# A change to a kernel

A Trainium2 kernel in raw Bass for eight cores. Each change is traced through the code before it is run; then its result is given, and at the end why.

## The inputs

From the reference program:

~~~python
D_MODEL = 1024
BATCH = 1
SEQ = 1024
DEPTH = 1
N_HEADS = 16
HEAD_DIM = 64
MIX_WIDTH = N_HEADS * HEAD_DIM
N_MIXERS = 2
SB_Q_BLOCK = 128
MOBA_BLOCK = 256
MOBA_TOPK = 3
MOBA_Q_CHUNK = 32
REL_BUCKETS = 32
REL_MAX_DIST = 128
LN_EPS = 1e-5
DEEPNORM_ALPHA = (2.0 * DEPTH) ** 0.25
DEEPNORM_BETA = (8.0 * DEPTH) ** -0.25
NEG_INF = -1e30
kernel_name = "hybrid_stickbreak_moba_deepnorm"
_drawn_inputs = setup_inputs
def setup_inputs(seed: int = 0) -> dict:
    key = jax.random.key(seed)
    kx, kin, kout, kg, kb, kr = jax.random.split(key, 6)
    x = jax.random.normal(kx, (BATCH, SEQ, D_MODEL), jnp.float32)
    w_in = jax.random.normal(kin, (DEPTH, D_MODEL, 4 * MIX_WIDTH), jnp.float32) * D_MODEL ** -0.5
    w_out = (jax.random.normal(kout, (DEPTH, MIX_WIDTH, D_MODEL), jnp.float32)
             * MIX_WIDTH ** -0.5 * DEEPNORM_BETA)
    ln_g = 1.0 + 0.02 * jax.random.normal(kg, (DEPTH, D_MODEL), jnp.float32)
    ln_b = 0.02 * jax.random.normal(kb, (DEPTH, D_MODEL), jnp.float32)
    rel_table = 0.2 * jax.random.normal(kr, (REL_BUCKETS, N_HEADS), jnp.float32)
    return {"x": x, "w_in": w_in, "w_out": w_out, "ln_g": ln_g, "ln_b": ln_b,
            "rel_table": rel_table}
def setup_inputs(seed=0):
    import zlib
    import numpy as np
    out = dict(_drawn_inputs(seed))
    spreads = {}
    factors = {}
    for name, (base, spread) in spreads.items():
        noise = np.random.default_rng([zlib.crc32(name.encode()), seed]).standard_normal(out[name].shape)
        drawn = base * np.exp(spread * noise) if base else spread * noise
        out[name] = __import__('jax').numpy.asarray(drawn.astype(out[name].dtype))
    for name, factor in factors.items():
        out[name] = (out[name] * factor).astype(out[name].dtype)
    return out
~~~

## The kernel

This version passes the check below. Parts that the changes do not touch are left out, as marked.

~~~python
from contextlib import ExitStack
import concourse.bass as bass
from concourse import mybir
F32 = mybir.dt.float32
F32R = mybir.dt.float32r
BF16 = mybir.dt.bfloat16
ALU = mybir.AluOpType
ACT = mybir.ActivationFunctionType
CORES = 8
P = 128
SEQ = 1024
DM = 1024
HEAD = 64
PAIRS = DM // (2 * HEAD)
KT = DM // P
ROWS = SEQ // CORES
LATE = ROWS // 2
HALF = SEQ // 2
QH = HALF // P
# ... lines 20 to 29 stand in the diff
PIECE_STARTS = (0, 2, 4)
PIECES = tuple(slice(a * P, b * P) for a, b in zip(PIECE_STARTS, (*PIECE_STARTS[1:], KT)))
PIECE_AFTER = {1: 1, 3: 2}
FIRST_ORDER = ((0, 0), (1, 0), (0, 1), (1, 1), (0, 2), (1, 2), (0, 3), (1, 3), (0, 4), (0, 5), (1, 4), (0, 6), (1, 5),
               (0, 7), (1, 6), (1, 7))
HALVES = (0, 1)
SAME_WEIGHTS = (0, 2, 1)
PROJ = (0, 1)
# ... lines 38 to 115 stand in the diff
        k_lo = sb("k_lo", [P, HALF], F32R)
        k_both = sb("k_both", [P, 2, HALF], F32R)
        q_diag = sb("q_diag", [P, 2, P], F32R)
# ... lines 119 to 126 stand in the diff
        wt1 = sb("wt1", [P, QH, 4, P], F32R)
        osum = sb("osum", [P, 2, ROWS])
        o_whole = sb("o_whole", [P, ROWS])
        gated = sb("gated", [P, ROWS])
        gated_hi = sb("gated_hi", [P, PAIRS, ROWS], F32R)
        gated_lo = sb("gated_lo", [P, PAIRS, ROWS], F32R)
        ident = sb("ident", [P, P])
        ident_r = sb("ident_r", [P, P], F32R)
        first = sb("first", [P, 1 + SEQ], BF16)
        stats = sb("stats", [P, 2, 6])
        moments = sb("moments", [P, 8])
# ... lines 138 to 152 stand in the diff
        x_lo_done = sem("x_lo_done")
        w_hi_done = [sem(f"w_hi_done_{n}") for n in ("qg", "k", "v")]
        w_split = [sem(f"w_split_{n}") for n in ("qg", "k", "v")]
        piece_split = sem("piece_split")
        cleared = sem("cleared")
        k_done = sem("k_done")
        v_done = sem("v_done")
        qg_done = sem("qg_done")
# ... lines 161 to 163 left out
        qg_split = sem("qg_split")
        k_hi_done = sem("k_hi_done")
        k_split = sem("k_split")
        v_hi_done = sem("v_hi_done")
        v_split = sem("v_split")
# ... lines 169 to 176 left out
        o_done = sem("o_done")
        o_moved = sem("o_moved")
        o_summed = sem("o_summed")
        o_added = sem("o_added")
        gated_parts = sem("gated_parts")
        gated_split = sem("gated_split")
        wo_hi_done = sem("wo_hi_done")
        wo_split = sem("wo_split")
        y_done = sem("y_done")
        res_hi_done = sem("res_hi_done")
        res_split = sem("res_split")
        chained = sem("chained")
        var_ready = sem("var_ready")
        root_done = sem("root_done")
        normed = sem("normed")
        stored = sem("stored")
# ... lines 193 to 222 stand in the diff
            engine.wait_ge(o_summed, 2 * p + 2)
            if p:
                engine.wait_ge(gated_parts, 2 * p)
            ops.tensor_tensor(o_whole[:, :], osum[:, 0, :], osum[:, 1, :], ALU.add).then_inc(o_added, 1)
            engine.wait_ge(o_added, p + 1)
            engine.wait_ge(qg_split, p + 1)
# ... lines 229 to 236 stand in the diff
        block = ctx.enter_context(nc.Block())
# ... lines 238 to 252 stand in the diff
                source = xT[n] if n < KT else xT_own
                sp.dma_start(x_raw[:, n % X_BUFS, :], source).then_inc(x_loaded[n % X_BUFS], 16)
            load_piece(0, 0)
            for h in HALVES:
                cols = slice(h * HALF, (h + 1) * HALF)
                sp.dma_start(x_raw[:, 0, cols], xT[0, :, cols]).then_inc(x0_loaded[h], 16)
            load_piece(1, 0)
# ... lines 260 to 292 stand in the diff
            sp.wait_ge(stored, 16 * len(STORES))
        @block.tensor
        def _(pe):
            def project_k(w_tiles, h, k, product, bank, last_product):
                w = w_tiles[product % 2][:, k * P:(k + 1) * P]
                x = (x_hi, x_hi, x_lo)[product][:, k, h * HALF:(h + 1) * HALF]
                last = k == KT - 1 and product == last_product
                mm = nc.tensor.matmul(ps[:, bank, :], w, x, start=(k == 0 and product == 0), stop=last)
                if last:
                    mm.then_inc(k_done, 1)
            def first_pairs():
                for p, k in FIRST_ORDER:
                    order = [(0, 0), (1, 0), (0, 1), (1, 1), (2, 0), (2, 1)] if k == 0 else (
                        [(product, h) for product in range(3) for h in HALVES])
                    for product, h in order:
                        if product == 0:
                            pe.wait_ge(x_hi_done, 1 + h if k == 0 else k + 2)
# ... lines 310 to 357 stand in the diff
                        x = (own_hi, own_hi, own_lo)[product][:, k, :]
                        w = (w_hi, w_lo, w_hi)[product][:, 2 * k * P:2 * (k + 1) * P]
                        last = k == KT - 1 and product == 2
                        mm = nc.tensor.matmul(ps[:, GB, 0:2 * P], x, w, start=(k == 0 and product == 0), stop=last)
                if piece == 1:
                    mm.then_inc(qg_done, 1)
            def turn_qg(p):
                if p == 0:
                    pe.wait_ge(consts_loaded, 32)
                else:
                    pe.wait_ge(qg_split, p)
# ... lines 369 to 371 left out
                mm.then_inc(qg_turned, 1)
            def scores(p, c):
                n = CHUNKS * p + c
                if c == 0:
                    pe.wait_ge(qg_split, p + 1)
                pe.wait_ge(k_split, n + 1)
# ... lines 378 to 389 left out
                mm.then_inc(z_done, 1)
            def turn(p, i):
                n = CHUNKS * p + i
                pe.wait_ge(w_ready, n + 1)
                if n >= 2:
                    pe.wait_ge(turned_split, n - 1)
                else:
                    pe.wait_ge(k_split, k_parts(1, n))
                for t in range(QH):
                    mm = nc.tensor.transpose(ps[:, turn_bank(p, i), t * P:(t + 1) * P], take[:, i, t * P:(t + 1) * P],
                                             ident[:, :])
                mm.then_inc(turned, 1)
# ... lines 402 to 423 stand in the diff
                for product in range(3):
                    g = (gated_hi, gated_hi, gated_lo)[product][:, e, :]
                    w = (wo_hi, wo_lo, wo_hi)[product][:, h, :]
                    last = e == OUT_ORDER[-1] and product == 2
                    mm = nc.tensor.matmul(ps[:, YB[h], :], g, w, start=(e == OUT_ORDER[0] and product == 0), stop=last)
                if last:
                    mm.then_inc(y_done, 1)
            def residual():
                pe.wait_ge(res_split, 1)
# ... lines 433 to 461 left out
        def _(act):
            def copy(dst, src):
                return nc.scalar.activation(dst, src, ACT.Copy)
            def x_high(n):
                act.wait_ge(x_loaded[n % X_BUFS], 16 * (n // X_BUFS + (1 if n % X_BUFS else 0)))
                dst = x_hi[:, n, :] if n < KT else own_hi[:, :, :].rearrange("p k q -> p (k q)")
# ... lines 468 to 484 stand in the diff
                    act.wait_ge(z_done, CHUNKS * p)
                bank = (TB if p == 1 else PROJ)[h]
                if h == 0:
                    copy(k_hi[:, :], ps[:, bank, :]).then_inc(k_hi_done, 1)
                else:
# ... lines 490 to 501 stand in the diff
                act.wait_ge(qg_done, p + 1)
                if p:
                    act.wait_ge(qg_turned, p)
                copy(qg[:, :], ps[:, GB, 0:2 * P]).then_inc(qg_copied, 1)
            def q_high(p):
                if p:
                    act.wait_ge(z_done, CHUNKS * p)
                    act.wait_ge(qg_split, p)
# ... lines 510 to 517 left out
                nc.scalar.activation(g_sig[:, :], ps[:, GB, 3 * P:4 * P], ACT.Sigmoid).then_inc(q_hi_done, 1)
            def sigmoids(p, c):
# ... lines 520 to 525 left out
                nc.scalar.activation(take[:, c, :], z, ACT.Sigmoid, scale=SCALE).then_inc(sigmoids_done, 1)
            def turned_high(p, i):
                act.wait_ge(turned, CHUNKS * p + i + 1)
                if p and i == 0:
                    act.wait_ge(o_done, 2 * p)
# ... lines 531 to 552 stand in the diff
            for h in HALVES:
                cols = slice(h * HALF, (h + 1) * HALF)
                act.wait_ge(x0_loaded[h], 16)
                copy(x_hi[:, 0, cols], x_raw[:, 0, cols]).then_inc(x_hi_done, 1)
            piece_high(1, 0)
# ... lines 558 to 567 stand in the diff
                elif step == "own":
# ... lines 569 to 580 stand in the diff
                    k_high(p, i)
                elif step == "v_read":
                    v_high(p, i)
                elif step == "turn_qg":
# ... lines 585 to 594 left out
        def _(dve):
            def x_low(n):
                dve.wait_ge(x_hi_done, n + 2)
                hi, lo = (x_hi[:, n, :], x_lo[:, n, :]) if n < KT else (
                    t[:, :, :].rearrange("p k q -> p (k q)") for t in (own_hi, own_lo))
                nc.vector.tensor_tensor(lo, x_raw[:, n % X_BUFS, :], hi.bitcast(F32),
                                        ALU.subtract).then_inc(x_lo_done, 1)
# ... lines 602 to 608 stand in the diff
                if h == 0:
                    dve.wait_ge(k_hi_done, CHUNKS * p + 1)
                    nc.vector.tensor_tensor(k_lo[:, :], ps[:, bank, :], k_hi[:, :].bitcast(F32),
                                            ALU.subtract).then_inc(k_split, 1)
                else:
                    for head in range(2):
                        dve.wait_ge(k_hi_done, CHUNKS * p + head + 2)
                        hi, lo = k_both[mine(head), head, :], k_both[mine(1 - head), head, :]
                        nc.vector.tensor_tensor(lo, ps[mine(head), bank, :], hi.bitcast(F32),
# ... lines 618 to 631 stand in the diff
                dve.wait_ge(sigmoids_done, n + 1)
                if n == 0:
                    dve.wait_ge(consts_loaded, 32)
                if c:
                    dve.wait_ge(carried, 2 * (p + 1))
                kept, at = keep[:, c, 0:HALF], first[:, 1 + HALF:]
                if c == 0:
                    kept, at = keep[:, 0, :], first[:, 0:1 + HALF]
                nc.vector.tensor_tensor_scan(kept, kept, at, 1.0 if c else 0.0, ALU.mult, ALU.max).then_inc(scanned, 1)
                dve.wait_ge(scanned, n + 1)
                if c == 0:
                    for head in range(2):
                        nc.vector.tensor_copy(keep[0:LATE, 1 + head, 0:1],
# ... lines 645 to 651 stand in the diff
            def turned_low(p, i):
                dve.wait_ge(turned_hi_done, CHUNKS * p + i + 1)
                hi, lo = turned_parts(i)
# ... lines 655 to 668 stand in the diff
            for h in HALVES:
                cols = slice(h * HALF, (h + 1) * HALF)
                dve.wait_ge(x_hi_done, h + 1)
                nc.vector.tensor_tensor(x_lo[:, 0, cols], x_raw[:, 0, cols], x_hi[:, 0, cols].bitcast(F32),
# ... lines 673 to 688 stand in the diff
                    x_low(KT)
                elif step == "k_read":
                    k_low(p, i)
                elif step == "turn_qg":
# ... lines 693 to 704 left out
            def chain(op, between=None):
# ... lines 706 to 709 left out
                dve.wait_ge(chained, steps[0])
# ... lines 711 to 717 left out
            dve.wait_ge(ln_loaded, 48)
# ... lines 719 to 729 left out
            chain(nc.vector.tensor_tensor(r, r, c, ALU.mult))
            for cols in STORES:
                nc.vector.scalar_tensor_tensor(y[:, cols], y[:, cols], r, ln_par[:, 1, cols], ALU.mult,
                                               ALU.add).then_inc(normed, 1)
# ... lines 734 to 750 stand in the diff
    import ml_dtypes
    import numpy as np
    from concourse.bass_utils import run_bass_kernel_spmd
    x, w_in, w_out = np.asarray(x), np.asarray(w_in), np.asarray(w_out)
    rows = x[0, ::-1]
    q, k, v, g = (w_in[0].reshape(KT, P, 4, PAIRS, P)[:, :, n].transpose(2, 1, 0, 3) for n in range(4))
    shared = {
# ... lines 758 to 764 stand in the diff
        "identity": np.eye(P, dtype=np.float32),
    }
    shared = {n: np.ascontiguousarray(a) for n, a in shared.items()}
    maps = []
    for core in range(CORES):
        own = rows[core::CORES]
# ... lines 771 to 773 left out
        first = np.concatenate([late, both], axis=1).astype(ml_dtypes.bfloat16)
# ... lines 775 to 791 left out
~~~

## The check

Each version is built for the chip and then run in the instruction-level simulator with its race detector on. The run must end, and the outputs must be finite and agree with the reference within bounds. A version can fail by a data race, a semaphore race, a deadlock, NaN or inf, wrong values, a read of memory that it has not written, or a refusal by the build. The simulator fills memory that was never written with NaN and refuses most reads of bytes that still belong to an earlier tile.

## Change 1, to the kernel above

~~~diff
--- before.py
+++ after.py
@@ -20,10 +20,11 @@
 SCALE = float(HEAD) ** -0.5
 ALPHA = 2.0 ** 0.25
 EPS = 1e-5
-QG_, K_, V_ = range(3)
-GROUP = 2
-GROUPS = PAIRS // GROUP
-V_COLS = GROUP * P
+QG_, K_, V_, WO_ = range(4)
+FIRST = 2
+V_PAIRS = 4
+GROUPS = PAIRS // V_PAIRS
+V_COLS = V_PAIRS * P
 W_COLS = (slice(0, 2 * DM), slice(2 * DM, 3 * DM), slice(3 * DM, 3 * DM + KT * V_COLS))
 W_SIZE = W_COLS[V_].stop
 UNITS = tuple(tuple(slice(a, a + DM) for a in range(whole.start, whole.stop, DM)) for whole in W_COLS)
@@ -38,78 +39,80 @@
 ZB = (2, 3)
 GB = 4
 TB = (5, 6)
-OB = (7, GB)
+OB = 7
 YB = PROJ
 X_BUFS = 4
 WARM_UP = 36
 CHUNKS = 3
-V_READS = KT // 2
+K_AFTER_TILES = {2: (0, 6), 5: (1, 2), 6: (1, 6)}
+TILES_AFTER_K = {(0, 0): 0, (1, 0): 4, (1, 4): 5}
+RAWS = 2
+SILUS = 3
 OUT_ORDER = tuple(range(PAIRS))
 STORES = (slice(0, HALF), slice(HALF, 3 * DM // 4), slice(3 * DM // 4, DM))
 def schedule():
-    steps = [("first", 0, 0), ("k_read", 0, 0), ("k_read", 0, 1), ("own", 0, 0), ("split_w", 0, (QG_, 0)),
-             ("split_w", 0, (QG_, 1)), ("split_w", 2, (K_, 0)), ("v", 0, 0), ("v", 0, 1), ("v_read", 0, 0),
-             ("v", 0, 2), ("qg", 0, 0), ("qg", 0, 1), ("v", 0, 3), ("turn_qg", 0, 0), ("v_read", 0, 1),
-             ("split_w", 1, (QG_, 0)), ("split_w", 1, (QG_, 1)), ("v", 0, 4), ("z", 0, 0), ("z", 0, 1), ("v", 0, 5),
-             ("v_read", 0, 2), ("z", 0, 2), ("k_read", 1, 0), ("k_read", 1, 1), ("qg", 1, 0), ("qg", 1, 1),
-             ("split_w", 2, (QG_, 0)), ("split_w", 2, (QG_, 1)), ("v", 0, 6), ("turn_qg", 1, 0), ("turn_w", 0, 0),
-             ("turn_read", 0, 0), ("v", 0, 7), ("v_read", 0, 3), ("turn_w", 0, 1), ("turn_read", 0, 1),
-             ("turn_w", 0, 2), ("turn_read", 0, 2), ("split_w", 1, (V_, 0)), ("split_w", 1, (V_, 1))]
-    steps += [("k", 2, (0, 0)), *values(0), ("gate", 0, 0), ("z", 1, 0), ("k", 2, (0, 1)), ("z", 1, 1), ("z", 1, 2),
-              ("qg", 2, 0), ("qg", 2, 1), ("split_w", 3, (QG_, 0)), ("split_w", 3, (QG_, 1)), ("k", 2, (1, 0)),
-              ("turn_qg", 2, 0), ("turn_w", 1, 0), ("turn_read", 1, 0), ("k_read", 2, 0), ("k", 2, (1, 1)),
-              ("k_read", 2, 1), ("turn_w", 1, 1), ("turn_read", 1, 1), ("turn_w", 1, 2), ("turn_read", 1, 2),
-              ("split_w", 3, (K_, 0)), ("z", 2, 0), ("v", 1, 0), *values(1), ("gate", 1, 0), ("z", 2, 1), ("z", 2, 2),
-              ("v", 1, 1), ("v_read", 1, 0), ("v", 1, 2), ("v", 1, 3), ("v_read", 1, 1)]
-    for p in range(3, PAIRS - 1):
-        o, g = p - 1, p // GROUP
-        next_qg = [("split_w", p + 1, (QG_, 0)), ("split_w", p + 1, (QG_, 1))]
-        next_k = [("split_w", p + 1, (K_, 0))]
-        if p % GROUP == 0:
-            steps += [("qg", p, 0), ("z", o, 1), ("qg", p, 1), ("z", o, 2)] + next_qg
-            steps += [("k", p, (0, 0)), ("k", p, (0, 1)), ("k_read", p, 0), ("turn_w", o, 0), ("turn_read", o, 0),
-                      ("turn_qg", p, 0), ("k", p, (1, 0)), ("turn_w", o, 1), ("turn_read", o, 1), ("turn_w", o, 2),
-                      ("turn_read", o, 2), ("k", p, (1, 1)), ("k_read", p, 1), *values(o), ("gate", o, 0)] + next_k
-            steps += [("z", p, 0), ("v", g, 0), ("z", p, 1), ("z", p, 2), ("v", g, 1), ("v_read", g, 0),
-                      ("v", g, 2), ("v", g, 3), ("v_read", g, 1)]
-        else:
-            steps += [("qg", p, 0), ("qg", p, 1)] + next_qg
-            steps += [("v", g, 4), ("turn_w", o, 0), ("turn_read", o, 0), ("v", g, 5), ("v_read", g, 2),
-                      ("turn_w", o, 1), ("turn_read", o, 1), ("turn_w", o, 2), ("turn_read", o, 2),
-                      ("turn_qg", p, 0), ("v", g, 6), ("v", g, 7), ("v_read", g, 3)]
-            steps += [("split_w", g + 1, (V_, 0)), ("split_w", g + 1, (V_, 1))]
-            steps += [("k", p, (0, 0)), ("values", o, 0), ("o_read", o, 0), ("k", p, (0, 1)), ("k_read", p, 0),
-                      ("values", o, 1), ("o_read", o, 1), ("gate", o, 0)]
-            steps += [("k", p, (1, 0)), ("k", p, (1, 1)), ("k_read", p, 1)] + next_k + [("z", p, 0)]
-    p, o, g = PAIRS - 1, PAIRS - 2, GROUPS - 1
-    steps += [("qg", p, 0), ("qg", p, 1), ("split_wo", 0, 0), ("split_wo", 1, 0), ("k", p, (0, 0)), ("turn_w", o, 0),
-              ("turn_read", o, 0), ("turn_qg", p, 0), ("k", p, (0, 1)), ("k_read", p, 0), ("turn_w", o, 1),
-              ("turn_read", o, 1), ("turn_w", o, 2), ("turn_read", o, 2), ("k", p, (1, 0)), ("split_wo", 3, 0),
-              ("k", p, (1, 1)), ("k_read", p, 1), ("split_wo", 4, 0), ("v", g, 4), ("z", p, 0), ("v", g, 5),
-              ("v_read", g, 2), ("z", p, 1), ("z", p, 2), ("split_wo", 2, 0), ("v", g, 6), ("split_wo", 5, 0),
-              ("turn_w", p, 0), ("v", g, 7), ("v_read", g, 3), ("turn_w", p, 1), ("split_wo", 6, 0), ("out", 0, 0),
-              ("out", 1, 0), ("values", o, 0), ("values", o, 1), ("turn_read", p, 0), ("turn_read", p, 1),
-              ("o_read", o, 0), ("o_read", o, 1), ("gate", o, 0), ("split_wo", 7, 0), ("out", 0, 1), ("out", 1, 1),
-              ("out", 2, 0), ("out", 2, 1), ("turn_w", p, 2), ("turn_read", p, 2), ("out", 3, 0), ("out", 3, 1),
-              *values(p), ("gate", p, 0), ("out", 4, 0), ("out", 4, 1), ("residual", 0, 0), ("out", 5, 0),
-              ("out", 5, 1), ("out", 6, 0), ("out", 7, 0), ("out", 6, 1), ("out", 7, 1)]
+    def split(n, part):
+        return [("split_w", n, (part, u)) for u in range(len(UNITS[part]))]
+    def turn(p, *chunks):
+        return [(step, p, i) for i in chunks for step in ("turn_w", "turn_read")]
+    def tile(g, kt):
+        return [("v", g, kt), ("v_read", g, kt)]
+    first_v = split(0, V_)
+    steps = [("first", 0, 0), *first_v[:3], ("k_read", 0, 0), ("k_read", 0, 1), first_v[3], ("own", 0, 0),
+             *split(0, QG_), *split(2, K_)]
+    steps += [*tile(0, 0), *tile(0, 1), ("qg", 0, 0), ("qg", 0, 1), *split(1, QG_), ("v", 0, 2), ("turn_qg", 0, 0),
+              ("v_read", 0, 2), *tile(0, 3), ("z", 0, 0), ("z", 0, 1), *tile(0, 4), ("z", 0, 2), ("k_read", 1, 0),
+              ("k_read", 1, 1), ("qg", 1, 0), ("qg", 1, 1), *split(2, QG_), *tile(0, 5), ("turn_qg", 1, 0),
+              *turn(0, 0, 1, 2), *tile(0, 6), ("z", 1, 0), ("z", 1, 1), *tile(0, 7), ("z", 1, 2)]
+    steps += [("k", 2, (0, 0)), ("qg", 2, 0), ("qg", 2, 1), *split(3, QG_), *values(0), ("gate", 0, 0),
+              ("k", 2, (0, 1)), ("k_read", 2, 0), ("turn_qg", 2, 0), *turn(1, 0), ("k", 2, (1, 0)), *turn(1, 1, 2),
+              ("split_w", 1, (V_, 0)), ("k", 2, (1, 1)), ("k_read", 2, 1), *values(1), ("gate", 1, 0), *split(3, K_),
+              ("z", 2, 0)]
+    for p in range(3, V_PAIRS + 1):
+        o = p - 1
+        steps += [("qg", p, 0), ("z", o, 1), ("qg", p, 1), ("z", o, 2), *split(p + 1, QG_), ("k", p, (0, 0)),
+                  ("k", p, (0, 1)), ("k_read", p, 0), *turn(o, 0), ("turn_qg", p, 0), ("k", p, (1, 0)), *turn(o, 1, 2),
+                  ("split_w", 1, (V_, 1 if p == 3 else 3)), ("k", p, (1, 1)), ("k_read", p, 1), *values(o),
+                  ("gate", o, 0), *split(p + 1, K_)] + [("split_w", 1, (V_, 2))] * (p == 3) + [("z", p, 0)]
+    steps += [("v", 1, 0), ("z", 4, 1), ("z", 4, 2), ("v_read", 1, 0), *tile(1, 1), ("qg", 5, 0), ("qg", 5, 1),
+              *split(6, QG_), *tile(1, 2), *tile(1, 3), *turn(4, 0, 1, 2), ("turn_qg", 5, 0), ("k", 5, (0, 0)),
+              ("k", 5, (0, 1)), ("k_read", 5, 0), ("k", 5, (1, 0)), ("k", 5, (1, 1)), ("k_read", 5, 1), *split(6, K_),
+              *tile(1, 4), ("z", 5, 0), *tile(1, 5), ("z", 5, 1), ("z", 5, 2), ("qg", 6, 0), ("qg", 6, 1),
+              *split(7, QG_), *tile(1, 6), ("turn_qg", 6, 0), *tile(1, 7)]
+    steps += [("k", 6, (0, 0)), *values(4), ("gate", 4, 0), ("split_wo", 0, 0), ("k", 6, (0, 1)), ("k_read", 6, 0),
+              *turn(5, 0), ("k", 6, (1, 0)), *turn(5, 1, 2), ("split_wo", 1, 0), ("k", 6, (1, 1)), ("k_read", 6, 1),
+              *values(5), ("gate", 5, 0), *split(7, K_), ("z", 6, 0)]
+    steps += [("qg", 7, 0), ("z", 6, 1), ("qg", 7, 1), ("z", 6, 2), ("split_wo", 2, 0), ("k", 7, (0, 0)),
+              ("k", 7, (0, 1)), ("k_read", 7, 0), *turn(6, 0), ("turn_qg", 7, 0), ("split_wo", 3, 0), ("k", 7, (1, 0)),
+              *turn(6, 1, 2), ("split_wo", 4, 0), ("k", 7, (1, 1)), ("k_read", 7, 1), ("z", 7, 0), *values(6),
+              ("gate", 6, 0), ("z", 7, 1), ("z", 7, 2), ("split_wo", 5, 0)]
+    steps += [("out", 0, 0), ("out", 0, 1), ("out", 1, 0), ("out", 1, 1), ("out", 2, 0), ("out", 2, 1), *turn(7, 0, 1),
+              ("out", 3, 0), ("out", 3, 1), *turn(7, 2), ("split_wo", 6, 0), ("res", 0, 0), ("out", 4, 0), ("out", 4, 1),
+              *values(7), ("gate", 7, 0), ("split_wo", 7, 0), ("residual", 0, 0), ("out", 5, 0), ("out", 5, 1),
+              ("out", 6, 0), ("out", 6, 1), ("out", 7, 0), ("out", 7, 1)]
     return steps
 def values(p):
     return [("values", p, 0), ("values", p, 1), ("o_read", p, 0), ("o_read", p, 1)]
 STEPS = schedule()
+RING = [(K_, 0, 0), (V_, 0, 0)] + [(i[0], n, i[1]) for step, n, i in STEPS if step == "split_w" and n] + [
+    (WO_, n, 0) for step, n, _ in STEPS if step == "split_wo"]
+RING_AT = {item: at for at, item in enumerate(RING)}
 def stick_breaking_rows(nc, xT, xT_own, x_own, w_qg, w_k, w_v, w_out, ln_g, ln_b, identity, first_key, out):
     with ExitStack() as ctx:
+        starts = {}
         def sb(name, shape, dt=F32):
+            starts[name] = -(-nc.sbuf_base // 32) * 32
             return ctx.enter_context(nc.sbuf_tensor(name, shape, dt))
+        def over(name, home, column, shape):
+            return nc.alloc_sbuf_tensor_at(name, shape, F32, offset=starts[home] + 4 * column)
         def sem(name):
             return ctx.enter_context(nc.semaphore(name))
         ps = ctx.enter_context(nc.psum_tensor("ps", [P, 8, HALF], F32))
-        x_raw = sb("x_raw", [P, X_BUFS, SEQ])
         x_hi = sb("x_hi", [P, KT, SEQ], F32R)
         x_lo = sb("x_lo", [P, KT, SEQ], F32R)
         own_hi = sb("own_hi", [P, KT, ROWS], F32R)
         own_lo = sb("own_lo", [P, KT, ROWS], F32R)
-        w_raw = sb("w_raw", [P, W_SIZE])
+        w_raw = sb("w_raw", [P, RAWS, DM])
         w_hi = sb("w_hi", [P, W_SIZE], F32R)
         w_lo = sb("w_lo", [P, W_SIZE], F32R)
         k_hi = sb("k_hi", [P, HALF], F32R)
@@ -119,8 +122,8 @@
         q_own = sb("q_own", [P, 2, 2, P], F32R)
         qg = sb("qg", [P, 2 * P])
         g_sig = sb("g_sig", [P, ROWS])
-        silu = sb("silu", [P, 2, ROWS])
-        vv = sb("vv", [P, KT, 2 * GROUP, 2 * HEAD], F32R)
+        silu = sb("silu", [P, SILUS, ROWS])
+        vv = sb("vv", [P, KT, 2 * V_PAIRS, 2 * HEAD], F32R)
         keep = sb("keep", [P, CHUNKS, 1 + HALF])
         take = sb("take", [P, CHUNKS, HALF])
         wt0 = sb("wt0", [P, QH, 2, P], F32R)
@@ -138,15 +141,22 @@
         vv_cols = vv[:, :, :, :].rearrange("p k h d -> p (k h d)")
         take_cols = take[:, :, :].rearrange("p c k -> p (c k)")
         k1_raw, k1_hi, k1_lo = take_cols[:, 0:DM], vv_cols[:, 0:DM], vv_cols[:, DM:2 * DM]
-        ln_par = x_raw[:, 1:3, :]
-        res = x_raw[:, 3, :]
-        y = x_raw[:, 0, :]
+        x_raw = over("x_raw", "vv", (KT - X_BUFS) * DM, [P, X_BUFS, SEQ])
+        v1_raw, v2_raw = (over(f"v{u}_raw", "vv", (u + 1) * DM, [P, DM]) for u in (1, 2))
+        v3_raw, qg0_raw = (over(name, "wt1", at * DM, [P, DM]) for at, name in enumerate(("v3_raw", "qg0_raw")))
+        qg1_raw = over("qg1_raw", "wt0", 0, [P, DM])
+        early_raw = {(V_, 1): v1_raw[:, :], (V_, 2): v2_raw[:, :], (V_, 3): v3_raw[:, :], (QG_, 0): qg0_raw[:, :],
+                     (QG_, 1): qg1_raw[:, :]}
+        ln_par = over("ln_par", "x_hi", DM, [P, 2, DM])
+        res_raw = over("res_raw", "x_hi", 3 * DM, [P, DM])
+        y = over("y", "x_lo", DM, [P, DM])
+        res = res_raw[:, :]
         res_hi, res_lo = (t[:, :, :].rearrange("p k q -> p (k q)") for t in (own_hi, own_lo))
         x0_loaded = [sem(f"x0_loaded{h}") for h in HALVES]
         x_loaded = [sem(f"x_loaded{b}") for b in range(X_BUFS)]
-        w_loaded = [[sem(f"w_loaded_{n}{u}") for u in range(len(units))] for n, units in zip(("qg", "k", "v"), UNITS)]
-        piece_loaded = [[sem(f"piece_loaded{p}{n}") for n in range(len(PIECES))] for p in range(GROUP)]
-        wo_loaded = [sem(f"wo_loaded{e}") for e in range(PAIRS)]
+        raw_loaded = [sem(f"raw_loaded{slot}") for slot in range(RAWS)]
+        early_loaded = {key: sem(f"early_loaded_{('qg', 'k', 'v')[key[0]]}{key[1]}") for key in early_raw}
+        piece_loaded = [[sem(f"piece_loaded{p}{n}") for n in range(len(PIECES))] for p in range(FIRST)]
         consts_loaded = sem("consts_loaded")
         ln_loaded = sem("ln_loaded")
         x_hi_done = sem("x_hi_done")
@@ -193,30 +203,44 @@
         def k_parts(p, h):
             return CHUNKS * p + (1, CHUNKS)[h]
         def hi_count(part, n, u):
-            return len(UNITS[part]) * n + u + 1 if part != K_ else n + 1 + GROUP * (len(PIECES) - 1)
+            return len(UNITS[part]) * n + u + 1 if part != K_ else n + 1 + FIRST * (len(PIECES) - 1)
         def wait_split(engine, part, n, u):
-            if part == K_ and n < GROUP:
-                engine.wait_ge(piece_split, GROUP * (len(PIECES) - 1) + n + 1)
+            if part == WO_:
+                engine.wait_ge(wo_split, WO_ORDER.index(n) + 1)
+            elif part == K_ and n < FIRST:
+                engine.wait_ge(piece_split, FIRST * (len(PIECES) - 1) + n + 1)
             else:
-                engine.wait_ge(w_split[part], n - GROUP + 1 if part == K_ else len(UNITS[part]) * n + u + 1)
+                engine.wait_ge(w_split[part], n - FIRST + 1 if part == K_ else len(UNITS[part]) * n + u + 1)
         def wo_parts(e):
-            if e < 3 or e == 7:
-                at = min(e, 3) * DM
-                return [halves(t[:, at:at + DM]) for t in (w_hi, w_lo)]
-            return [t[:, 2 * (e - 3):2 * (e - 3) + 2, 0:HALF] for t in (x_hi, x_lo)]
-        def wo_raw(e):
-            n = WO_PLACE.get(e, e)
-            return w_raw[:, n * DM:(n + 1) * DM]
+            if e == 7:
+                return [halves(t[:, 0, :]) for t in (x_hi, x_lo)]
+            cols = (*UNITS[V_], *UNITS[QG_], *UNITS[K_])[e]
+            return [halves(t[:, cols]) for t in (w_hi, w_lo)]
+        def raw_of(part, n, u):
+            if n == 0 and (part, u) in early_raw:
+                return early_raw[part, u]
+            return w_raw[:, RING_AT[part, n, u] % RAWS, :]
         def halves(ap):
             return ap.rearrange("p (h c) -> p h c", h=2)
+        def raw_sem(part, n, u):
+            if n == 0 and (part, u) in early_raw:
+                return early_loaded[part, u]
+            return raw_loaded[RING_AT[part, n, u] % RAWS]
+        def wait_raw(engine, part, n, u):
+            if n == 0 and (part, u) in early_raw:
+                engine.wait_ge(early_loaded[part, u], 16)
+            else:
+                at = RING_AT[part, n, u]
+                engine.wait_ge(raw_loaded[at % RAWS], 16 * (at // RAWS + at % RAWS))
         def turned_parts(i):
             tile, slot = ((wt0, 0), (wt1, 0), (wt1, 2))[i]
             return tile[:, :, slot, :], tile[:, :, slot + 1, :]
         def turn_bank(p, i):
             return TB[(CHUNKS * p + i) % 2]
         def value_tiles(j):
-            tiles = vv[:, 2 * j:2 * j + 2, :, :].rearrange("p k h d -> p (k h) d")
-            return tiles[:, :, 0:HEAD], tiles[:, :, HEAD:2 * HEAD]
+            return vv[:, j, :, 0:HEAD], vv[:, j, :, HEAD:2 * HEAD]
+        def o_cols(head):
+            return slice(2 * ROWS * head, 2 * ROWS * (head + 1))
         def mine(head):
             return slice(head * HEAD, (head + 1) * HEAD)
         def gate(engine, ops, p):
@@ -229,8 +253,8 @@
             if p:
                 engine.wait_ge(gated_split, p)
             o = o_whole[:, :]
-            ops.tensor_tensor(gated[:, :], o, silu[:, p % 2, :], ALU.mult).then_inc(gated_parts, 1)
-            ops.tensor_tensor(gated_hi[:, p, :], o, silu[:, p % 2, :], ALU.mult).then_inc(gated_parts, 1)
+            ops.tensor_tensor(gated[:, :], o, silu[:, p % SILUS, :], ALU.mult).then_inc(gated_parts, 1)
+            ops.tensor_tensor(gated_hi[:, p, :], o, silu[:, p % SILUS, :], ALU.mult).then_inc(gated_parts, 1)
             engine.wait_ge(gated_parts, 2 * p + 2)
             ops.tensor_tensor(gated_lo[:, p, :], gated[:, :], gated_hi[:, p, :].bitcast(F32),
                               ALU.subtract).then_inc(gated_split, 1)
@@ -238,15 +262,11 @@
         @block.sync
         def _(sp):
             def load_piece(p, n):
-                raw = k1_raw if p else w_raw[:, W_COLS[K_]]
+                raw = k1_raw if p else raw_of(K_, 0, 0)
                 sp.dma_start(raw[:, PIECES[n]], w_k[p, :, PIECES[n]]).then_inc(piece_loaded[p][n], 16)
-            def load_w(n, part):
-                before = GROUP - 1 if part == K_ and n == GROUP else n - 1
+            def load_w(n, part, u):
                 source = (w_qg, w_k, w_v)[part]
-                for u, cols in enumerate(UNITS[part]):
-                    if before >= 0:
-                        wait_split(sp, part, before, u)
-                    sp.dma_start(w_raw[:, cols], source[n, :, u * DM:(u + 1) * DM]).then_inc(w_loaded[part][u], 16)
+                sp.dma_start(raw_of(part, n, u), source[n, :, u * DM:(u + 1) * DM]).then_inc(raw_sem(part, n, u), 16)
             def load_x(n):
                 if n >= X_BUFS:
                     sp.wait_ge(x_lo_done, n - X_BUFS + 2)
@@ -260,33 +280,27 @@
             for n in range(1, KT):
                 load_x(n)
                 if n in PIECE_AFTER:
-                    for p in range(GROUP):
+                    for p in range(FIRST):
                         load_piece(p, PIECE_AFTER[n])
-            load_w(0, V_)
+            for u in range(len(UNITS[V_])):
+                load_w(0, V_, u)
             load_x(KT)
-            load_w(0, QG_)
+            for u in range(len(UNITS[QG_])):
+                load_w(0, QG_, u)
             sp.dma_start(ident[:, :], identity).then_inc(consts_loaded, 16)
             sp.dma_start(first[:, :], first_key).then_inc(consts_loaded, 16)
-            load_w(GROUP, K_)
-            load_w(1, QG_)
-            load_w(1, V_)
-            for p in range(GROUP, PAIRS):
-                load_w(p, QG_)
-                if p > GROUP:
-                    load_w(p, K_)
-                if p % GROUP and p < PAIRS - 1:
-                    load_w(p // GROUP + 1, V_)
-            sp.wait_ge(x_lo_done, KT + 2)
+            for at in range(RAWS, len(RING)):
+                part, n, u = RING[at]
+                wait_split(sp, *RING[at - RAWS])
+                if part == WO_:
+                    sp.dma_start(raw_of(part, n, u), w_out[n]).then_inc(raw_sem(part, n, u), 16)
+                else:
+                    load_w(n, part, u)
+            sp.wait_ge(k_done, 2 * PAIRS)
+            sp.wait_ge(v_done, KT * GROUPS)
             sp.dma_start(ln_par[:, 0, :], ln_g.broadcast_to([P, DM])).then_inc(ln_loaded, 16)
             sp.dma_start(ln_par[:, 1, :], ln_b.broadcast_to([P, DM])).then_inc(ln_loaded, 16)
             sp.dma_start(res, x_own).then_inc(ln_loaded, 16)
-            for e in (3, 4, 0, 1, 2, 5, 6, 7):
-                if e < 5:
-                    part, u = ((QG_, 0), (QG_, 1), (K_, 0), (V_, 0), (V_, 1))[e]
-                    wait_split(sp, part, (GROUPS if part == V_ else PAIRS) - 1, u)
-                else:
-                    sp.wait_ge(wo_split, WO_ORDER.index(WO_PLACE[e]) + 1)
-                sp.dma_start(wo_raw(e), w_out[e]).then_inc(wo_loaded[e], 16)
             for n, cols in enumerate(STORES):
                 sp.wait_ge(normed, n + 1)
                 sp.dma_start(out[:, cols], y[:, cols]).then_inc(stored, 16)
@@ -310,48 +324,42 @@
                         if product == 2:
                             pe.wait_ge(x_lo_done, 1 + h if k == 0 else k + 2)
                         if k in PIECE_STARTS and product < 2:
-                            pe.wait_ge(piece_split if product else w_hi_done[K_], GROUP * PIECE_STARTS.index(k) + p + 1)
+                            pe.wait_ge(piece_split if product else w_hi_done[K_], FIRST * PIECE_STARTS.index(k) + p + 1)
                         w = (k1_hi, k1_lo) if p else (w_hi[:, W_COLS[K_]], w_lo[:, W_COLS[K_]])
                         project_k(w, h, k, product, (TB if p else PROJ)[h], 2)
             def keys(p, h, piece):
                 if piece == 0:
                     wait_split(pe, K_, p, 0)
-                    if p == PAIRS - 1:
-                        pe.wait_ge(v_split, V_READS * (GROUPS - 1) + h + 1)
-                    elif p % GROUP or p == GROUP:
-                        pe.wait_ge(v_split, V_READS * ((p - 1) // GROUP) + 2 + h + 1)
+                    if p in K_AFTER_TILES:
+                        g, kt = K_AFTER_TILES[p]
+                        pe.wait_ge(v_split, KT * g + kt + h + 1)
                     else:
                         pe.wait_ge(k_split, k_parts(p - 1, h))
                 for k in range(piece * KT // 2, (piece + 1) * KT // 2):
                     for product in SAME_WEIGHTS:
                         project_k((w_hi[:, W_COLS[K_]], w_lo[:, W_COLS[K_]]), h, k, product, PROJ[h], SAME_WEIGHTS[-1])
             def project_v(g, kt):
-                if kt in (0, 2):
-                    pe.wait_ge(k_split, k_parts(GROUP * g, kt // 2))
-                elif kt in (4, 6):
-                    pe.wait_ge(v_split, V_READS * g + kt // 2 - 1)
-                    if g == GROUPS - 1:
-                        pe.wait_ge(k_split, k_parts(PAIRS - 1, kt // 2 - 2))
-                at = kt % 2 * V_COLS
+                if (g, kt - kt % 2) in TILES_AFTER_K:
+                    pe.wait_ge(k_split, k_parts(TILES_AFTER_K[g, kt - kt % 2], kt % 2))
+                else:
+                    pe.wait_ge(v_split, KT * g + kt - 1)
                 for k in range(KT):
-                    if kt == 0 and k % (KT // 2) == 0:
-                        wait_split(pe, V_, g, k // (KT // 2))
+                    if kt == 0 and k % 2 == 0:
+                        wait_split(pe, V_, g, k // 2)
                     start = W_COLS[V_].start + k * V_COLS
                     for product in range(3):
                         x = (x_hi, x_hi, x_lo)[product][:, k, kt * P:(kt + 1) * P]
                         w = (w_hi, w_lo, w_hi)[product][:, start:start + V_COLS]
-                        mm = nc.tensor.matmul(ps[:, PROJ[kt // 2 % 2], at:at + V_COLS], x, w,
-                                              start=(k == 0 and product == 0), stop=(k == KT - 1 and product == 2))
-                if kt % 2:
-                    mm.then_inc(v_done, 1)
+                        mm = nc.tensor.matmul(ps[:, PROJ[kt % 2], :], x, w, start=(k == 0 and product == 0),
+                                              stop=(k == KT - 1 and product == 2))
+                mm.then_inc(v_done, 1)
             def project_qg(p, piece):
                 if piece == 0:
                     if p == 0:
                         pe.wait_ge(x_lo_done, KT + 2)
                     else:
                         pe.wait_ge(qg_copied, p)
-                    if p >= 2:
-                        pe.wait_ge(o_summed, 2 * p - 2)
+                        pe.wait_ge(qg_split, p)
                 wait_split(pe, QG_, p, piece)
                 for k in range(piece * KT // 2, (piece + 1) * KT // 2):
                     for product in range(3):
@@ -402,22 +410,21 @@
             def values(p, head):
                 pe.wait_ge(turned_split, CHUNKS * p + 2 + head)
                 if head == 0:
-                    pe.wait_ge(v_split, V_READS * (p // GROUP + 1))
+                    pe.wait_ge(v_split, KT * (p // V_PAIRS + 1))
                     if p:
-                        pe.wait_ge(o_summed, 2 * p - 1)
-                else:
-                    pe.wait_ge(qg_split, min(p + 2, PAIRS))
-                whole = ps[:, OB[head], 0:2 * ROWS].rearrange("p (b s q) -> p b s q", b=2, s=2)
+                        pe.wait_ge(o_summed, 2 * p)
+                cols = o_cols(head)
+                whole = ps[:, OB, cols].rearrange("p (b s q) -> p b s q", b=2, s=2)
                 for n, kt in enumerate([*range(QH, KT), *range(QH)]):
                     if kt >= QH:
-                        o, w = ps[:, OB[head], 0:2 * ROWS], wt1[:, kt - QH, 2 * head:2 * head + 2, :]
+                        o, w = ps[:, OB, cols], wt1[:, kt - QH, 2 * head:2 * head + 2, :]
                     else:
                         o, w = whole[:, :, 0, :], wt0[:, kt, :, mine(head)]
-                    mm = nc.tensor.matmul(o, vv[:, kt, p % GROUP * 2 + head, :], w, start=(n == 0), stop=(n == KT - 1))
+                    mm = nc.tensor.matmul(o, vv[:, kt, p % V_PAIRS * 2 + head, :], w, start=(n == 0), stop=(n == KT - 1))
                 mm.then_inc(o_done, 1)
             def output(e, h):
                 if e == OUT_ORDER[0]:
-                    pe.wait_ge(v_split, V_READS * GROUPS - 1 + h)
+                    pe.wait_ge(k_split, k_parts(PAIRS - 1, h))
                 pe.wait_ge(gated_split, e + 1)
                 pe.wait_ge(wo_split, WO_ORDER.index(e) + 1)
                 wo_hi, wo_lo = wo_parts(e)
@@ -468,17 +475,17 @@
                 copy(dst, x_raw[:, n % X_BUFS, :]).then_inc(x_hi_done, 1)
             def piece_high(p, n):
                 act.wait_ge(piece_loaded[p][n], 16)
-                raw, hi = (k1_raw, k1_hi) if p else (t[:, W_COLS[K_]] for t in (w_raw, w_hi))
+                raw, hi = (k1_raw, k1_hi) if p else (raw_of(K_, 0, 0), w_hi[:, W_COLS[K_]])
                 copy(hi[:, PIECES[n]], raw[:, PIECES[n]]).then_inc(w_hi_done[K_], 1)
             def w_high(n, part, u):
-                act.wait_ge(w_loaded[part][u], 16 * (n + 1 - (GROUP if part == K_ else 0)))
+                wait_raw(act, part, n, u)
                 if part == QG_ and n:
                     act.wait_ge(qg_done, n)
                 elif part == K_:
-                    act.wait_ge(k_done, 2 * (n if n > GROUP else 1))
+                    act.wait_ge(k_done, 2 * (n if n > FIRST else 1))
                 elif part == V_ and n:
-                    act.wait_ge(v_done, V_READS * n)
-                copy(w_hi[:, UNITS[part][u]], w_raw[:, UNITS[part][u]]).then_inc(w_hi_done[part], 1)
+                    act.wait_ge(v_done, KT * n)
+                copy(w_hi[:, UNITS[part][u]], raw_of(part, n, u)).then_inc(w_hi_done[part], 1)
             def k_high(p, h):
                 act.wait_ge(k_done, 2 * p + h + 1)
                 if p:
@@ -490,12 +497,12 @@
                     for head in range(2):
                         copy(k_both[mine(head), head, :], ps[mine(head), bank, :]).then_inc(k_hi_done, 1)
             def v_high(g, j):
-                act.wait_ge(v_done, V_READS * g + j + 1)
+                act.wait_ge(v_done, KT * g + j + 1)
                 if j == 0:
                     if g:
-                        act.wait_ge(o_done, 2 * GROUP * g)
+                        act.wait_ge(o_done, 2 * V_PAIRS * g)
                     else:
-                        act.wait_ge(k_done, 2 * GROUP)
+                        act.wait_ge(k_done, 2 * FIRST)
                 src = ps[:, PROJ[j % 2], :].rearrange("p (n d) -> p n d", d=HEAD)
                 copy(value_tiles(j)[0], src).then_inc(v_hi_done, 1)
             def copy_qg(p):
@@ -531,22 +538,21 @@
                 src = ps[:, turn_bank(p, i), :].rearrange("p (t q) -> p t q", t=QH)
                 copy(turned_parts(i)[0], src).then_inc(turned_hi_done, 1)
             def move_o(p, head):
-                act.wait_ge(o_done, 2 * p + head + 1)
+                act.wait_ge(o_done, 2 * p + 2)
                 if p:
                     act.wait_ge(o_added, p)
                 other = mine(1 - head)
-                src = ps[other, OB[head], 0:2 * ROWS].rearrange("p (b q) -> p b q", b=2)
+                src = ps[other, OB, o_cols(head)].rearrange("p (b q) -> p b q", b=2)
                 copy(osum[mine(head), :, :], src).then_inc(o_moved, 1)
             def wo_high(e):
-                act.wait_ge(wo_loaded[e], 16)
-                if e < 2:
+                wait_raw(act, WO_, e, 0)
+                if e < 4:
+                    act.wait_ge(v_done, KT * GROUPS)
+                elif e < 6:
                     act.wait_ge(qg_done, PAIRS)
-                elif e == 7:
-                    act.wait_ge(v_done, V_READS * GROUPS)
                 else:
-                    act.wait_ge(v_done, V_READS * (GROUPS - 1) + 2)
-                    act.wait_ge(k_done, 2 * PAIRS - (0 if e == 2 else 1))
-                copy(wo_parts(e)[0], halves(wo_raw(e))).then_inc(wo_hi_done, 1)
+                    act.wait_ge(k_done, 2 * PAIRS)
+                copy(wo_parts(e)[0], halves(raw_of(WO_, e, 0))).then_inc(wo_hi_done, 1)
             act.wait_ge(cleared, 1)
             nc.scalar.activation(g_sig[:, 0:1], keep[:, 0, 0:1], ACT.Sigmoid)
             piece_high(0, 0)
@@ -558,10 +564,8 @@
             for n in range(1, KT):
                 x_high(n)
                 if n in PIECE_AFTER:
-                    for p in range(GROUP):
+                    for p in range(FIRST):
                         piece_high(p, PIECE_AFTER[n])
-            for u in range(2):
-                w_high(0, V_, u)
             for step, p, i in STEPS:
                 if step == "split_w":
                     w_high(p, *i)
@@ -569,12 +573,12 @@
                     x_high(KT)
                 elif step == "split_wo":
                     wo_high(p)
-                    if p == WO_ORDER[1]:
-                        act.wait_ge(ln_loaded, 48)
-                        act.wait_ge(consts_loaded, 32)
-                        act.wait_ge(qg_done, PAIRS)
-                        copy(ident_r[:, :], ident[:, :])
-                        nc.scalar.activation(res_hi, res, ACT.Copy, scale=ALPHA).then_inc(res_hi_done, 1)
+                elif step == "res":
+                    act.wait_ge(ln_loaded, 48)
+                    act.wait_ge(consts_loaded, 32)
+                    act.wait_ge(qg_done, PAIRS)
+                    copy(ident_r[:, :], ident[:, :])
+                    nc.scalar.activation(res_hi, res, ACT.Copy, scale=ALPHA).then_inc(res_hi_done, 1)
                 elif step == "qg" and i == 1:
                     copy_qg(p)
                 elif step == "k_read":
@@ -602,7 +606,7 @@
             def w_low(n, part, u):
                 dve.wait_ge(w_hi_done[part], hi_count(part, n, u))
                 cols = UNITS[part][u]
-                nc.vector.tensor_tensor(w_lo[:, cols], w_raw[:, cols], w_hi[:, cols].bitcast(F32),
+                nc.vector.tensor_tensor(w_lo[:, cols], raw_of(part, n, u), w_hi[:, cols].bitcast(F32),
                                         ALU.subtract).then_inc(w_split[part], 1)
             def k_low(p, h):
                 bank = (TB if p == 1 else PROJ)[h]
@@ -618,14 +622,14 @@
                                                 ALU.subtract).then_inc(k_split, 1)
             def q_low(p):
                 dve.wait_ge(q_hi_done, p + 1)
-                if p >= 2:
-                    dve.wait_ge(gated_parts, 2 * (p - 1))
+                if p >= SILUS:
+                    dve.wait_ge(gated_parts, 2 * (p - SILUS + 1))
                 for head in range(2):
                     src, hi = ps[mine(head), GB, 2 * P:3 * P], q_own[mine(head), head, 0, :].bitcast(F32)
                     nc.vector.tensor_tensor(q_diag[mine(head), 1, mine(head)], src[:, 0:LATE], hi[:, 0:LATE],
                                             ALU.subtract)
                     nc.vector.tensor_tensor(q_own[mine(head), head, 1, :], src, hi, ALU.subtract)
-                nc.vector.tensor_tensor(silu[:, p % 2, :], ps[:, GB, 3 * P:4 * P], g_sig[:, :],
+                nc.vector.tensor_tensor(silu[:, p % SILUS, :], ps[:, GB, 3 * P:4 * P], g_sig[:, :],
                                         ALU.mult).then_inc(qg_split, 1)
             def weights(p, c):
                 n = CHUNKS * p + c
@@ -645,7 +649,7 @@
                                               keep[mine(head), 0, HALF:]).then_inc(carried, 1)
                 nc.vector.tensor_tensor(take[:, c, :], take[:, c, :], keep[:, c, 0:HALF], ALU.mult).then_inc(w_ready, 1)
             def v_low(g, j):
-                dve.wait_ge(v_hi_done, V_READS * g + j + 1)
+                dve.wait_ge(v_hi_done, KT * g + j + 1)
                 hi, lo = value_tiles(j)
                 src = ps[:, PROJ[j % 2], :].rearrange("p (n d) -> p n d", d=HEAD)
                 nc.vector.tensor_tensor(lo, src, hi.bitcast(F32), ALU.subtract).then_inc(v_split, 1)
@@ -655,14 +659,14 @@
                 src = ps[:, turn_bank(p, i), :].rearrange("p (t q) -> p t q", t=QH)
                 nc.vector.tensor_tensor(lo, src, hi.bitcast(F32), ALU.subtract).then_inc(turned_split, 1)
             def sum_o(p, head):
-                dve.wait_ge(o_moved, 2 * p + head + 1)
+                dve.wait_ge(o_moved, 2 * p + 2)
                 o = osum[mine(head), :, :]
-                src = ps[mine(head), OB[head], 0:2 * ROWS].rearrange("p (b q) -> p b q", b=2)
+                src = ps[mine(head), OB, o_cols(head)].rearrange("p (b q) -> p b q", b=2)
                 nc.vector.tensor_tensor(o, src, o, ALU.add).then_inc(o_summed, 1)
             def wo_low(e):
                 dve.wait_ge(wo_hi_done, WO_ORDER.index(e) + 1)
                 hi, lo = wo_parts(e)
-                nc.vector.tensor_tensor(lo, halves(wo_raw(e)), hi.bitcast(F32), ALU.subtract).then_inc(wo_split, 1)
+                nc.vector.tensor_tensor(lo, halves(raw_of(WO_, e, 0)), hi.bitcast(F32), ALU.subtract).then_inc(wo_split, 1)
             nc.vector.memset(keep[:, :, 0:1], 0.0)
             nc.vector.memset(q_diag[:, :, :].bitcast(F32), 0.0).then_inc(cleared, 1)
             nc.vector.memset(q_own[:, :, 1, :].bitcast(F32), 0.0).then_inc(cleared, 1)
@@ -673,16 +677,14 @@
                                         ALU.subtract).then_inc(x_lo_done, 1)
             for n in range(1, KT):
                 x_low(n)
-            for u in range(2):
-                w_low(0, V_, u)
             dve.wait_ge(cleared, 2)
             for step, p, i in STEPS:
                 if step == "split_wo":
                     wo_low(p)
-                    if p == WO_ORDER[1]:
-                        dve.wait_ge(res_hi_done, 1)
-                        nc.vector.scalar_tensor_tensor(res_lo, res, ALPHA, res_hi.bitcast(F32), ALU.mult,
-                                                       ALU.subtract).then_inc(res_split, 1)
+                elif step == "res":
+                    dve.wait_ge(res_hi_done, 1)
+                    nc.vector.scalar_tensor_tensor(res_lo, res, ALPHA, res_hi.bitcast(F32), ALU.mult,
+                                                   ALU.subtract).then_inc(res_split, 1)
                 elif step == "split_w":
                     w_low(p, *i)
                 elif step == "own":
@@ -734,17 +736,16 @@
         @block.gpsimd
         def _(pool):
             def piece_low(p, n):
-                pool.wait_ge(w_hi_done[K_], GROUP * n + p + 1)
-                raw, hi, lo = (k1_raw, k1_hi, k1_lo) if p else (t[:, W_COLS[K_]] for t in (w_raw, w_hi, w_lo))
+                pool.wait_ge(w_hi_done[K_], FIRST * n + p + 1)
+                raw, hi, lo = (k1_raw, k1_hi, k1_lo) if p else (raw_of(K_, 0, 0), w_hi[:, W_COLS[K_]], w_lo[:, W_COLS[K_]])
                 nc.gpsimd.tensor_tensor(lo[:, PIECES[n]], raw[:, PIECES[n]], hi[:, PIECES[n]].bitcast(F32),
                                         ALU.subtract).then_inc(piece_split, 1)
             for n in range(len(PIECES)):
-                for p in range(GROUP):
+                for p in range(FIRST):
                     piece_low(p, n)
             for step, p, i in STEPS:
                 if step == "gate" and p < PAIRS - 1:
                     gate(pool, nc.gpsimd, p)
-WO_PLACE = {5: 0, 6: 1, 7: 2}
 WO_ORDER = [p for step, p, _ in STEPS if step == "split_wo"]
 def kernel(x, w_in, w_out, ln_g, ln_b, rel_table):
     import concourse.bacc as bacc
@@ -758,7 +759,7 @@
         "xT": rows.T.reshape(KT, P, SEQ),
         "w_qg": np.concatenate([q, g], axis=3).reshape(PAIRS, P, 2 * DM),
         "w_k": k.reshape(PAIRS, P, DM),
-        "w_v": v.reshape(GROUPS, GROUP, P, KT, P).transpose(0, 2, 3, 1, 4).reshape(GROUPS, P, KT * V_COLS),
+        "w_v": v.reshape(GROUPS, V_PAIRS, P, KT, P).transpose(0, 2, 3, 1, 4).reshape(GROUPS, P, KT * V_COLS),
         "w_out": w_out[0].reshape(PAIRS, P, DM),
         "ln_g": np.asarray(ln_g),
         "ln_b": np.asarray(ln_b),
~~~

### Trace

1. Hunks in diff order.
- Constants: `WO_` is added. `GROUP` splits into `FIRST = 2` and `V_PAIRS = 4`, so `V_COLS` is 512, `GROUPS` 2 and `UNITS[V_]` four slices of 1024.
- Banks and schedule: `OB` becomes bank 7 alone, `SILUS = 3`, `STEPS` is rewritten, and `RING`/`RING_AT` are new.
- Buffers: `w_raw` becomes two slots. `x_raw`, five early raws, `ln_par`, `res_raw` and `y` are laid over `vv`, `wt0`, `wt1`, `x_hi` and `x_lo`. `silu` and `vv` grow.
- Semaphores: `raw_loaded` (2) and `early_loaded` (5) replace `w_loaded` and `wo_loaded`.
- Helpers: `wait_split`, `wo_parts`, `raw_of`, `wait_raw`, `value_tiles`, `o_cols`.
- SP: ring loads replace the old sequence of later `load_w` calls and the old `w_out` loop.
- PE: waits of `keys`, `project_v`, `project_qg`, `values`, `output`.
- ACT/DVE: counts in `v_high`, `move_o`, `sum_o`, `q_low`, `wo_high`; the step "res" is split out.
- Pool and host: `FIRST`, `raw_of`, and the `w_v` layout.

2. Space, in fp32 elements per partition.
- `x_hi`+`x_lo` 16384, own parts 2048, `w_raw` 2048, `w_hi`+`w_lo` 2×7168 = 14336: 34816.
- k tiles 2048, `q_diag` 256, `q_own` 512, `qg` 256, `g_sig` 128, `silu` 384: 38400.
- `vv` 8192, `keep` 1539, `take` 1536, `wt0` 1024, `wt1` 2048: 52739.
- `osum` 256, `o_whole` 128, `gated` 128, gated parts 2048, identities 256: 55555, or 222220 bytes.
- With `first` 2050, stats 48, moments 32 and 32-byte rounding: about 224416 bytes against 229376 active.

The Trainium skill's SBUF page gives about 208 KiB usable after the descriptor scratch. The same sum for the version before is 54936 elements, 219744 bytes, already above that, and it was accepted, so the full scratch is not charged here. The remaining gap is 4960 bytes. A smaller unseen reserve would be the only refusal; this stays a small risk.

3. Do the overlays collide? `x_raw` starts at column 4·1024 of `vv` and ends at 8192. `k1_hi` is 0..1023, `k1_lo` 1024..2047, `v1_raw` 2048.., `v2_raw` 3072..4095: disjoint. `v3_raw` and `qg0_raw` fill the 2048 of `wt1`, and `qg1_raw` the 1024 of `wt0`. `starts[name]` rounds up to 32, which is right if allocation aligns to 32; the builder line is not printed.

4. Does `v_high` overwrite live raws in `vv`? Tile j writes columns j·1024..
- Tile 0: `act.wait_ge(k_done, 2 * FIRST)` is 4, after pair 1 read `k1_hi`/`k1_lo`.
- Tiles 2 and 3 sit on `v1_raw`/`v2_raw`. Their `v_done` follows the PE's `wait_split(pe, V_, g, k // 2)` for u = 0..3, each raised by the DVE read.
- Tile 4 sits on `x_raw[0]`, used by the own load. `x_low(KT)` comes first, through `pe.wait_ge(x_lo_done, KT + 2)` in `qg` 0, which the PE meets before `v` (0,4).

`turned_high(0, ·)` overwrites the raws in `wt0`/`wt1` only after ACT passed `qg_done` 1, behind the PE's waits on both QG splits and all V splits. Closed.

5. Ring counts. Items: 0 (K,0), slot 0, loaded on `piece_loaded`; 1 (V,0,0), slot 1; 2 (K,2,0); 3 (QG,1,0); and so on. `16 * (at // RAWS + at % RAWS)`: at 1 gives 16, at 2 gives 16 (item 0 never raised `raw_loaded[0]`), at 3 gives 32, at 4 gives 32. Each matches its slot. Reuse waits on the split of item at−2: for item 2, `piece_split` ≥ 2·2+0+1 = 5, the third piece of pair 0. For WO 7 it is WO 5, count 6. Each load waits for the previous one in its slot to have been consumed, so two DMAs never share a count. `RING` follows `STEPS`, the order ACT and DVE split in, and V group 1 units appear as 0, 1, 2, 3. Closed.

6. Are `w_hi`/`w_lo` rewritten early? `w_high` K 2 waits `k_done` 2: pair 0 ends before pair 1 in `FIRST_ORDER`, and pair 1 uses `k1_*`. K 3 waits 6, V 1 waits `v_done` 8, QG n waits `qg_done` n. WO 0..3 wait `v_done` 16, WO 4 and 5 wait `qg_done` 8 and follow `qg` 7, WO 6 and 7 wait `k_done` 16. WO 7 writes `x_hi[:, 0]`; the last V tile precedes the last key product on the PE, and the skill's TensorE page has matmuls complete in program order.

7. PROJ banks.
- `project_v`: tile 0 waits `k_parts(0,0)`, tile 1 `k_parts(0,1)`; tile kt otherwise waits `KT*g + kt - 1`, exactly tile kt−2.
- `keys(2)`: tiles 6 and 7, counts 7 and 8. `keys(5)`: 11 and 12. `keys(6)`: 15 and 16. `keys` 3, 4, 7 wait on the previous pair.
- V (1,0) waits pair 4, V (1,4) pair 5.
- `output` waits `k_parts(7, h)`.

Each names the bank's last reader. DVE reads a V bank only after `v_hi_done`, so ACT and DVE do not meet there.

8. Bank 7 with both heads. The PSUM page says `first_mm` clears the bits of the whole bank × quadrants. Head 1's start comes after head 0's stop, so no open sum is lost and head 0's data stays. `move_o` waits `o_done` 2p+2, `sum_o` waits `o_moved` 2p+2, and `values(p,0)` waits `o_summed` 2p; for p = 1 that is 2. No two engines overlap in the bank.

9. GB. The old `o_summed` wait in `project_qg` goes, since no head uses GB now. The new `qg_split ≥ p` keeps the next product away from `q_low`'s reads. `qg` p stands after a first `z` of p−1, which already needs `qg_split` p, so it cannot deadlock. Between (3,0) and (3,1) only `z` runs, so no start in GB breaks that sum.

10. `silu` by three: `q_low(6)` waits `gated_parts` 8, gate 3, which stands in the p = 4 round; `q_low(7)` waits 10, gate 4, also earlier. `turned_high(p,0)` waits `o_done` 2p: `values` p−1 precedes `turn` p for all p, including values(4) before turn(5). `v_high(1,0)` waits `o_done` 8, values 0..3.

11. Deadlock? Every wait found points to an earlier step, and `k_read` p follows z(p−1,2) everywhere. "res" needs `ln_loaded` 48; SP gets there after the WO 7 load (needs WO 5 split), `k_done` 16 and `v_done` 16, all before "res". `residual` then needs `res_split`, also earlier.

12. Tail overlays. `ln_par` and `res_raw` take rows 1..3 of `x_hi`; SP waits `k_done` 16 and `v_done` 16 first. `y` is row 1 of `x_lo`; its first writes are in lines left out. Shapes: `wo_parts` gives [P, 2, 512] from 1024 columns, seven slices for e = 0..6. V output is 512 fp32, one bank. The `w_v` transpose yields (group, P, KT, 4, 128), agreeing with `k * V_COLS` and `p % V_PAIRS * 2 + head`.

13. No fault was found. The riskiest access is the tile write of `v_high` over `x_raw` and the early raws, closed by the PE's `wait_split` and `x_lo_done` waits ahead of `v_done`. What remains is the 4960-byte space margin, placement of the overlays, and the omitted z-bank waits. Forecast: the version passes.

Verdict before the run: it passes the check (chance of passing: 80 in 100).

### Result

The version deadlocked.

~~~text
DeadlockException: Deadlock detected!
simulate(): machine quiescent with 15 timeline(s) still parked — deadlock:
  Core 0: DVE waits for ACT, ACT waits for SP, SP waits for DVE.
  Core 0: DVE is stuck at I-2741 (TensorTensor, kernel.py:669): wo_hi_done (Sem156) is 1 and must be >= 2. ACT I-2280 (Activation, kernel.py:471) would add 1, but comes 1 instruction after I-2279, where ACT is stuck; 6 more instructions would 
~~~

## Trying a fix

DVE's line says `wo_hi_done` is 1 and must be >= 2: it stands in `wo_low(1)`. ACT, at I-2279, waits on SP in `wo_high(1)`; the message is cut after that. `RING` lists every `split_w` before every `split_wo`, so (K_, 7, 0) is item 25, WO 0 item 26 and WO 1 item 27. SP loads item 27 only after `wait_split` on item 25. `STEPS` however has `("split_wo", 1, 0)` before `*split(7, K_)`, so the split that SP awaits follows the one awaiting SP. Step 5's claim that `RING` follows `STEPS` fails there. A repair can give loads and splits one order. Merging both kinds in `RING` does so for every pair and keeps the schedule; moving steps would mend only this place.

~~~diff
--- before.py
+++ after.py
@@ -95,6 +95,6 @@
     return [("values", p, 0), ("values", p, 1), ("o_read", p, 0), ("o_read", p, 1)]
 STEPS = schedule()
-RING = [(K_, 0, 0), (V_, 0, 0)] + [(i[0], n, i[1]) for step, n, i in STEPS if step == "split_w" and n] + [
-    (WO_, n, 0) for step, n, _ in STEPS if step == "split_wo"]
+RING = [(K_, 0, 0), (V_, 0, 0)] + [(WO_, n, 0) if step == "split_wo" else (i[0], n, i[1]) for step, n, i in STEPS
+                                   if step == "split_wo" or (step == "split_w" and n)]
 RING_AT = {item: at for at, item in enumerate(RING)}
 def stick_breaking_rows(nc, xT, xT_own, x_own, w_qg, w_k, w_v, w_out, ln_g, ln_b, identity, first_key, out):
~~~

WO 0, WO 1 and (K_, 7, 0) become items 25, 26 and 27. Their loads wait for the splits of (QG_, 7, 0), (QG_, 7, 1) and WO 0, all earlier in `STEPS`; WO 3 waits for the split of (K_, 7, 0). Slots and counts come from `RING_AT`, so they move together, and no space is added. The remaining risk is a race in the tail or an omitted wait that the deadlock hid; it is modest. Chance of passing: 87 in 100.

The patched version passed the check.

The run bears out the merged `RING`: the deadlock is gone and no further fault shows in this check. The patched version was not run on a chip. The patch cures the fault. It keeps the schedule, the two slots and their overlap, and gives up no part of the change. SP now loads (K_, 7, 0) after WO 0 and WO 1. The printed code shows no other place to mend.

## Why change 1 failed

Deciding rule, from the code: SP issues the ring loads in order, and a slot is freed only by the split of the item `RAWS` places earlier. That split must not come after one that needs the load being issued or a later load in the ring.

Before the change, `w_raw` had a fixed place for each unit, and SP loaded `w_out` after all projection weights. That matched `STEPS`, where every `split_w` stood before the first `split_wo`.

A chip would hang too (not run): the waits cannot be met, which the skill's hang page lists as a cause.

The trace in hindsight. Step 5 went wrong: "`RING` follows `STEPS`, the order ACT and DVE split in". Its formula and early counts hold, but the listing stopped after index 3. Listing indices 23 to 27 and comparing them with the steps would have shown the cycle.

Step 11, "Every wait found points to an earlier step", repeats the error: SP's wait before WO 1 points to a later one. The failing run never gets as far as its "res" chain.

Step 2's 219744 bytes for the version before exceed 208 KiB, so the inference stands; space was not the fault. Step 13's "No fault was found" and its forecast that the version passes rest on steps 5 and 11 and were wrong; its list of what remains leaves out the ring order, and with that mended the patched version passes.

To carry over. When loads move to a shared ring whose slots are freed by the consumers' steps, write out the ring and the consumers' step list side by side to the end. For each load, check that the item RAWS places earlier is split before the item being loaded and before every later item of the ring, since the loads are issued in order.
